# A change to a kernel

A Trainium2 kernel in raw Bass. Each change is traced through the code before it is run; then its result is given, and at the end why.

## The inputs

From the reference program:

~~~python
D_MODEL = 2048
BATCH = 1
SEQ = 256
DEPTH = 1
D_MIX = D_MODEL
D_CONV = D_MIX // 2
CONV_HEADS = 16
D_POOL = D_MIX - D_CONV
POOL_WINDOWS = (2, 4, 8, 16)
N_POOL_GROUPS = len(POOL_WINDOWS)
POOL_GROUP_DIM = D_POOL // N_POOL_GROUPS
CONV_WIDTH = 3
D_IN_PROJ = 3 * D_CONV + D_POOL
D_FF = 4 * D_MODEL
EPS = 1e-6
kernel_name = "hybrid_shortconv_pool_sqrelu_trunk"
_drawn_inputs = setup_inputs
def setup_inputs(seed: int = 0) -> dict:
    key = jax.random.key(seed)
    ks = jax.random.split(key, 12)
    f32 = jnp.float32
    x = jax.random.normal(ks[0], (BATCH, SEQ, D_MODEL), f32)
    w_in = jax.random.normal(ks[1], (DEPTH, D_MODEL, D_IN_PROJ), f32) * D_MODEL ** -0.5
    conv_w = jax.random.normal(ks[2], (DEPTH, CONV_WIDTH, D_CONV), f32) * CONV_WIDTH ** -0.5
    pool_w = jax.random.normal(ks[3], (DEPTH, N_POOL_GROUPS, POOL_GROUP_DIM, POOL_GROUP_DIM), f32) * POOL_GROUP_DIM ** -0.5
    pool_scale = 1.0 + 0.1 * jax.random.normal(ks[4], (DEPTH, D_POOL), f32)
    w_out = jax.random.normal(ks[5], (DEPTH, D_MIX, D_MODEL), f32) * D_MIX ** -0.5
    norm_mix = 1.0 + 0.05 * jax.random.normal(ks[6], (DEPTH, D_MODEL), f32)
    norm_mlp = 1.0 + 0.05 * jax.random.normal(ks[7], (DEPTH, D_MODEL), f32)
    w_up = jax.random.normal(ks[8], (DEPTH, D_MODEL, D_FF), f32) * D_MODEL ** -0.5
    w_down = jax.random.normal(ks[9], (DEPTH, D_FF, D_MODEL), f32) * D_FF ** -0.5
    norm_final = 1.0 + 0.05 * jax.random.normal(ks[10], (D_MODEL,), f32)
    return {"x": x, "w_in": w_in, "conv_w": conv_w, "pool_w": pool_w, "pool_scale": pool_scale,
            "w_out": w_out, "norm_mix": norm_mix, "norm_mlp": norm_mlp, "w_up": w_up,
            "w_down": w_down, "norm_final": norm_final}
def setup_inputs(seed=0):
    import zlib
    import numpy as np
    out = dict(_drawn_inputs(seed))
    spreads = {}
    factors = {}
    for name, (base, spread) in spreads.items():
        noise = np.random.default_rng([zlib.crc32(name.encode()), seed]).standard_normal(out[name].shape)
        drawn = base * np.exp(spread * noise) if base else spread * noise
        out[name] = __import__('jax').numpy.asarray(drawn.astype(out[name].dtype))
    for name, factor in factors.items():
        out[name] = (out[name] * factor).astype(out[name].dtype)
    return out
~~~

## The kernel

This version passes the check below. Parts that the changes do not touch are left out, as marked.

~~~python
import concourse.bass as bass
from concourse import mybir
from contextlib import ExitStack
import numpy as np
D = 2048
S = 256
P = 128
D_CONV = D_POOL = D // 2
WINDOWS = (2, 4, 8, 16)
GROUP = D_POOL // len(WINDOWS)
D_FF = 4 * D
EPS = 1e-6
KT = D // P
NT = 4
BLOCK_COLS = NT * P
CHUNKS = 4
CK = KT // CHUNKS
CHUNK_W = CK * BLOCK_COLS
IN_BLOCKS = (3 * D_CONV + D_POOL) // BLOCK_COLS
OUT_BLOCKS = D // BLOCK_COLS
PARTS = D_FF // D
PART_BLOCKS = 2 * OUT_BLOCKS
FIRST_OUT = IN_BLOCKS
FIRST_UP = FIRST_OUT + OUT_BLOCKS
BLOCKS = FIRST_UP + PARTS * PART_BLOCKS
POOL_JOBS = 2
HALVES = S // P
IN_CROSSES = IN_BLOCKS + POOL_JOBS
POOL_AFTER = 6
PAD = max(WINDOWS) // 2
EDGE = max(WINDOWS)
G_MIX, G_MLP = 0, KT
CONV_W = 2 * KT
POOL_SCALE = CONV_W + 3 * (KT // 2)
EDGE_INV = POOL_SCALE + KT // 2
IDENT = EDGE_INV + len(WINDOWS) * EDGE
PARAMS = IDENT + P
WARM_UP = 12
def turn(n):
    return n if isinstance(n, int) and n < POOL_AFTER else n + POOL_JOBS
def build(nc, x_t, x_rows, w_stream, pool_w, params, g_final, out):
    F32, F32R = mybir.dt.float32, mybir.dt.float32r
    ALU, ACT = mybir.AluOpType, mybir.ActivationFunctionType
    ctx = ExitStack()
    with ctx:
        def sb(name, shape, dt=F32):
            return ctx.enter_context(nc.sbuf_tensor(name, shape, dt))
        def sem(name):
            return ctx.enter_context(nc.semaphore(name))
        w_raw = sb("w_raw", [P, CHUNKS, CHUNK_W])
        w_hi = sb("w_hi", [P, CHUNKS, CHUNK_W], F32R)
        w_lo = sb("w_lo", [P, CHUNKS, CHUNK_W], F32R)
        x = sb("x", [P, HALVES, D])
        act_a = sb("act_a", [P, KT, 2 * S], F32R)
        act_b = sb("act_b", [P, KT, 2 * S], F32R)
        mix_mem = sb("mix_mem", [P, (KT // 2) * (PAD + S) + (KT // 2) * (2 + S)])
        win = sb("win", [P, 2, 2, PAD + S])
        cross = sb("cross", [P, NT, S])
        val = sb("val", [P, NT, S])
# ... lines 60 to 65 left out
        ps = ctx.enter_context(nc.psum_tensor("ps", [P, 2 * NT, 2 * S], F32))
# ... lines 67 to 70 left out
        pool_raw = mix_mem[:, u_at:u_at + CHUNK_W]
        x_feat = mix_mem[:, 0:KT * S].rearrange("p (k s) -> p k s", k=KT)
        g_row = mix_mem[:, 0:D]
        def junk(t):
            return cross[:, 2 * t:2 * t + 2, :]
        def junk_wide(t):
            return act_b[:, 4 * t:4 * t + 4, :]
# ... lines 78 to 87 left out
        raw_loaded = [sem(f"raw_loaded{c}") for c in range(CHUNKS)]
        piece_hi = sem("piece_hi")
        piece_lo = sem("piece_lo")
        hi_ready = sem("hi_ready")
        lo_ready = sem("lo_ready")
        chunk_used = sem("chunk_used")
        cross_ready = sem("cross_ready")
        summed = sem("summed")
# ... lines 96 to 98 left out
        act_ready = sem("act_ready")
        value_ready = sem("value_ready")
# ... lines 101 to 108 left out
        spread = sem("spread")
        inv_rms_ready = sem("inv_rms_ready")
        turned = sem("turned")
        half_done = sem("half_done")
        half_updated = sem("half_updated")
        half_scaled = sem("half_scaled")
        g_loaded = sem("g_loaded")
# ... lines 116 to 131 left out
        out_stored = sem("out_stored")
        def bank_halves(parity, half):
            return ps[:, NT * parity:NT * parity + NT, half * S:(half + 1) * S]
        def turned_tile(j, i):
            at = S * (i % 2)
            return ps[:, NT * (j % 2) + 2 + i // 2, at:at + S]
        def row_banks(parity):
            return ps[:, NT * parity:NT * parity + HALVES, :]
        def x_cols(j):
            return x[:, :, BLOCK_COLS * j:BLOCK_COLS * (j + 1)]
        def hi(a, k0, k1):
            return a[:, k0:k1, 0:S]
        def lo(a, k0, k1):
            return a[:, k0:k1, S:2 * S]
        def col(c):
            return prm[:, c:c + 1]
        def piece(k):
            return slice(BLOCK_COLS * (k % CK), BLOCK_COLS * (k % CK + 1))
        def is_last(k):
            return k % CK == CK - 1
        block = ctx.enter_context(nc.Block())
        @block.sync
        def _(sp):
            def load_x(k0, k1, loaded):
                sp.dma_start(x_feat[:, k0:k1, :], x_t[:, k0:k1, :]).then_inc(loaded, 16)
            def load_chunk(n, c):
                sp.wait_ge(lo_ready, 4 * n + (c - 3))
                sp.dma_start(w_raw[:, c, :], w_stream[bass.ds(4 * n + c, 1), :, :]
                             .rearrange("a p w -> (a p) w")).then_inc(raw_loaded[c], 16)
            for k in range(KT):
                if k == 0:
                    load_x(0, 1, x_first_loaded)
                elif k == 1:
                    load_x(1, CK, x_loaded[0])
                elif k % CK == 0:
                    load_x(k, k + CK, x_loaded[k // CK])
                sp.dma_start(w_raw[:, k // CK, piece(k)], w_stream[k // CK, :, piece(k)])\
                  .then_inc(raw_loaded[k // CK] if is_last(k) else piece_loaded[k], 16)
            load_chunk(1, 0)
            load_chunk(1, 1)
            for t in range(HALVES):
                sp.dma_start(x[:, t, :], x_rows[:, t, :]).then_inc(x_rows_loaded[t], 16)
            load_chunk(1, 2)
            load_chunk(1, 3)
            with sp.Fori(2, BLOCKS) as n:
                for c in range(CHUNKS):
                    load_chunk(n, c)
            def store(t, j, piece_of_out):
                sp.dma_start(out[:, t, BLOCK_COLS * j:BLOCK_COLS * (j + 1)], piece_of_out)\
                  .then_inc(out_stored, 16)
            for t in range(HALVES):
                sp.wait_ge(out_by_dve, 2 * t + 1)
                store(t, 3, last_scaled[:, t, :])
                sp.wait_ge(out_by_act, 2 * t + 1)
                store(t, 0, x[:, t, 0:BLOCK_COLS])
                sp.wait_ge(out_by_dve, 2 * t + 2)
                store(t, 2, x[:, t, 2 * BLOCK_COLS:3 * BLOCK_COLS])
                sp.wait_ge(out_by_act, 2 * t + 2)
                store(t, 1, x[:, t, BLOCK_COLS:2 * BLOCK_COLS])
            sp.wait_ge(out_stored, 16 * HALVES * OUT_BLOCKS)
        @block.gpsimd
        def _(pool):
            pool.memset(ones[:, :], 1.0).then_inc(consts_set, 1)
            pool.memset(win[:, :, :, 0:PAD], 0.0).then_inc(consts_set, 1)
            pool.wait_ge(x_lo_ready, KT)
            pool.memset(v[:, :, 0:PAD], 0.0).then_inc(v_pads_zero, 1)
            pool.wait_ge(pool_w_ready, 1)
            pool.memset(u[:, :, 0:2], 0.0).then_inc(u_pads_zero, 1)
            pool.wait_ge(value_ready, 2)
            pool.dma_start(g_row, g_final[0:1, :].to_broadcast([P, D])).then_inc(g_loaded, 16)
        @block.tensor
        def _(pe):
            def by_hi(bank, weights_hi, act, first):
                return pe.matmul(ps[:, bank, :], weights_hi, act, start=first, stop=False)
            def by_lo(bank, weights_lo, act, last):
                return pe.matmul(ps[:, bank, 0:S], weights_lo, act[:, 0:S], start=False, stop=last)
            def hi_of_chunk(src, c, t):
                for k in range(CK):
                    for nt in range(NT):
# ... lines 211 to 234 left out
            def gemm_block(n, src, half, acts_before=None, norm=None, norm_after=0,
                           before_pool=False, turn_after=None):
                if not (isinstance(n, int) and n < 2):
                    pe.wait_ge(summed, n - 1 if before_pool else turn(n) - 1)
                for c in range(CHUNKS):
                    if acts_before is not None:
                        pe.wait_ge(act_ready, acts_before + (c + 1))
                    pe.wait_ge(hi_ready, 4 * n + (c + 1))
                    hi_of_chunk(src, c, half)
                    if norm is not None and c == norm_after // CK:
                        pe.wait_ge(summed, turn(n))
                        spread_norm(norm)
                    pe.wait_ge(lo_ready, 4 * n + (c + 1))
                    lo_of_chunk(src, c, half).then_inc(chunk_used, 1)
                    if turn_after is not None and c == 0:
                        turn_x(turn_after)
# ... lines 251 to 278 left out
            def row_block(n, parity, acts_before, turn_after=None):
                pe.wait_ge(summed, turn(n) - 1)
                for c in range(CHUNKS):
                    pe.wait_ge(act_ready, acts_before + (c + 1))
                    pe.wait_ge(lo_ready, 4 * n + (c + 1))
                    for k in range(CK):
                        mm = row_products(c, k, parity)
                    mm.then_inc(chunk_used, 1)
                    if turn_after is not None and c == 0:
                        turn_x(turn_after)
# ... lines 289 to 322 left out
            for j in range(OUT_BLOCKS):
                row_block(FIRST_OUT + j, j % 2, 0, turn_after=j - 1 if j else None)
            pe.wait_ge(act_ready, 4 + 3)
            gemm_block(FIRST_UP, act_a, 0, 4, turn_after=3)
            gemm_block(FIRST_UP + 1, act_a, 1, norm=1, norm_after=4)
            pe.wait_ge(inv_rms_ready, 2)
            gemm_block(FIRST_UP + 2, act_a, 0)
            gemm_block(FIRST_UP + 3, act_a, 1)
            def up_pair(n):
                gemm_block(n, act_a, 0)
                gemm_block(n + 1, act_a, 1)
            def down_pair(n, acts_before):
                row_block(n, 0, acts_before)
                row_block(n + 1, 1, acts_before)
            with pe.Fori(0, 2) as i:
                down_pair(2 * i + (FIRST_UP + 4), 8)
            with pe.Fori(1, PARTS - 1) as p:
                with pe.Fori(0, 2) as i:
                    up_pair(2 * i + PART_BLOCKS * p + FIRST_UP)
                with pe.Fori(0, 2) as i:
                    down_pair(2 * i + PART_BLOCKS * p + (FIRST_UP + 4), 4 * p + 8)
            with pe.Fori(0, 2) as i:
                up_pair(2 * i + (BLOCKS - PART_BLOCKS))
            down_pair(BLOCKS - 4, 4 * PARTS + 4)
            row_block(BLOCKS - 2, 0, 4 * PARTS + 4)
            pe.wait_ge(summed, turn(BLOCKS - 1) - 1)
            for t in range(HALVES):
                for c in range(CHUNKS):
                    if t == 0:
                        pe.wait_ge(act_ready, 4 * PARTS + 4 + (c + 1))
                        pe.wait_ge(lo_ready, 4 * (BLOCKS - 1) + (c + 1))
                    for k in range(CK):
                        mm = row_products(c, k, 1, (t,))
                mm.then_inc(half_done, 1)
        @block.scalar
        def _(act):
            act.dma_start(prm[:, :], params[:, :]).then_inc(params_loaded, 16)
            def split(n, c):
                act.wait_ge(raw_loaded[c], 16 * n + 16)
                if not (isinstance(n, int) and n == 0):
                    act.wait_ge(chunk_used, 4 * n + (c - 3))
                act.activation(w_hi[:, c, :], w_raw[:, c, :], ACT.Copy).then_inc(hi_ready, 1)
            def take_cross(t, parity):
                if not (isinstance(t, int) and t == 0):
                    act.wait_ge(summed, t)
                act.activation(cross[:, :, :], bank_halves(parity, 1), ACT.Copy).then_inc(cross_ready, 1)
            def take_block(n, parity):
                act.wait_ge(chunk_used, 4 * n + 4)
                take_cross(turn(n), parity)
            def section(n, before_last=None, parity=1):
                for c in range(CHUNKS - 1):
                    split(n, c)
                if before_last:
                    take_block(n - 1, parity)
                    before_last()
                split(n, CHUNKS - 1)
            def nothing():
                pass
            def act_b_hi(values, k0):
                def go():
                    act.wait_ge(value_ready, values)
                    act.activation(hi(act_b, k0, k0 + NT), val[:, :, :], ACT.Copy)\
                       .then_inc(act_hi_ready, 1)
                return go
# ... lines 387 to 390 left out
            def square_rows(j, before):
                for t in range(HALVES):
                    square_half(t, j, before + t + 1)
            def root(r, t0, t1):
                act.wait_ge(mean_ready, r + 1)
                act.activation(tok_root[:, t0:t1], tok_mean[:, t0:t1], ACT.Sqrt)\
                   .then_inc(root_ready, 1)
            def take_spread(r):
                act.wait_ge(spread, r + 1)
                act.activation(inv_rms[:, :], ps[:, 0, 0:S], ACT.Copy).then_inc(inv_rms_ready, 1)
# ... lines 401 to 472 left out
                                       scale=col(G_MLP + NT * j + i))
                a.then_inc(act_hi_ready, 1)
            root(1, 0, HALVES)
            def weights(n):
                for c in range(CHUNKS):
                    split(n, c)
            def up_down(n, p):
                for j in range(3):
                    section(n + (1 + j), act_b_hi(4 * p + (3 + j), NT * j), j % 2)
                section(n + 4, act_b_hi(4 * p + 6, NT * 3), 1)
                for j in range(3):
                    weights(n + (5 + j))
            n = FIRST_UP
            weights(n + 1)
            take_block(n, 0)
            take_spread(1)
            act_b_hi(3, 0)()
            for j in range(1, 4):
                section(n + (1 + j), act_b_hi(3 + j, NT * j), j % 2)
            for j in range(3):
                weights(n + (5 + j))
            with act.Fori(1, PARTS) as p:
                n = PART_BLOCKS * p + FIRST_UP
                weights(n)
                up_down(n, p)
            for j in range(3):
                act.wait_ge(summed, turn(BLOCKS - 4 + j) + 1)
                square_rows(j, HALVES * (1 + OUT_BLOCKS + j))
            for t in range(HALVES):
                act.wait_ge(half_updated, t + 1)
# ... lines 503 to 509 left out
        def _(dve):
            def split(n, c):
                dve.wait_ge(hi_ready, 4 * n + (c + 1))
                dve.tensor_tensor(out=w_lo[:, c, :], in0=w_raw[:, c, :],
                                  in1=w_hi[:, c, :].bitcast(F32), op=ALU.subtract)\
                   .then_inc(lo_ready, 1)
            def add_halves(t, parity, crosses):
                dve.wait_ge(cross_ready, crosses)
                dve.tensor_tensor(out=val[:, :, :], in0=bank_halves(parity, 0),
                                  in1=cross[:, :, :], op=ALU.add).then_inc(summed, 1)
                dve.wait_ge(summed, t + 1)
            def section(n, before_last, parity, crosses):
                for c in range(CHUNKS - 1):
                    split(n, c)
                add_halves(turn(n - 1), parity, crosses)
                before_last()
                split(n, CHUNKS - 1)
# ... lines 527 to 531 left out
            def row_section(n, parity, j):
                for c in range(CHUNKS - 1):
                    split(n, c)
                add_rows(n - 1, parity, j)
                split(n, CHUNKS - 1)
            def by_token():
                return inv_rms[:, None, :].to_broadcast([P, NT, S])
            def times_inv_rms(count, to):
                dve.tensor_tensor(out=to, in0=val[:, :, :], in1=by_token(), op=ALU.mult)\
                   .then_inc(normed, 1)
                dve.wait_ge(normed, count)
            def lo_of_val(count, k0):
                dve.wait_ge(act_hi_ready, count)
                dve.tensor_tensor(out=lo(act_b, k0, k0 + NT), in0=val[:, :, :],
                                  in1=hi(act_b, k0, k0 + NT).bitcast(F32), op=ALU.subtract)\
                   .then_inc(act_ready, 1)
                dve.wait_ge(act_ready, count)
# ... lines 549 to 552 left out
            def sum_squares(r, t0, t1, first, count):
                dve.wait_ge(ssq_ready, count)
                dve.tensor_reduce(out=tok_sum[:, t0:t1], in_=ssq[:, t0:t1, 0:OUT_BLOCKS],
                                  axis=mybir.AxisListType.X, op=ALU.add).then_inc(ssq_summed, 1)
                dve.wait_ge(ssq_summed, first)
# ... lines 558 to 572 left out
            def spread_rms(r):
                token_rms(r, 0, HALVES, ssq[:, :, 0] if r == 0 else tok_sum)
                for t in range(HALVES):
                    dve.tensor_scalar(diag[:, t, :], prm[:, IDENT:IDENT + P], r_tok[:, t:t + 1], None,
                                      op0=ALU.mult).then_inc(diag_ready, 1)
# ... lines 578 to 651 left out
                def go():
                    if j == 0:
                        dve.wait_ge(u_pads_zero, 1)
                    uj = u[:, NT * j:NT * j + NT, 2:2 + S]
                    times_inv_rms(3 + 2 * j, uj)
                    dve.tensor_tensor(out=uj, in0=uj, in1=by_token(), op=ALU.mult)\
                       .then_inc(normed, 1)
# ... lines 659 to 677 left out
                def go():
                    take_xt(j)
                    convolve(j)
                return go
            def b_block(j):
                def go():
                    times_inv_rms(7 + j, val[:, :, :])
                    dve.tensor_tensor(out=val[:, :, :], in0=val[:, :, :],
                                      in1=conv[:, NT * j:NT * j + NT, PAD:PAD + S], op=ALU.mult)\
                       .then_inc(value_ready, 1)
                    dve.wait_ge(value_ready, j + 1)
                    lo_of_val(3 + j, 8 + NT * j)
# ... lines 690 to 716 left out
            for j in range(OUT_BLOCKS):
                row_section(FIRST_OUT + 1 + j, j % 2, j)
                dve.wait_ge(act_hi_ready, 4 + j + 1)
                for i in range(NT):
                    op = lo_of_scaled(act_a[:, NT * j + i, :], turned_tile(j, i), G_MLP + NT * j + i)
                op.then_inc(act_ready, 1)
            sum_squares(1, 0, HALVES, 1, HALVES * (1 + OUT_BLOCKS))
            spread_rms(1)
            def up(p, j):
                def go():
                    times_inv_rms(4 * p + (9 + j), val[:, :, :])
                    dve.scalar_tensor_tensor(out=val[:, :, :], in0=val[:, :, :], scalar=0.0,
                                             in1=val[:, :, :], op0=ALU.max, op1=ALU.mult)\
                       .then_inc(value_ready, 1)
                    dve.wait_ge(value_ready, 4 * p + (3 + j))
                    lo_of_val(4 * p + (9 + j), NT * j)
                return go
            n = FIRST_UP
            for c in range(CHUNKS):
                split(n + 1, c)
            add_halves(turn(n), 0, IN_CROSSES + 1)
            dve.wait_ge(inv_rms_ready, 2)
            up(0, 0)()
            for j in range(1, 4):
                section(n + (1 + j), up(0, j), j % 2, IN_CROSSES + j + 1)
            for j in range(3):
                row_section(n + (5 + j), j % 2, j)
            with dve.Fori(1, PARTS) as p:
                n = PART_BLOCKS * p + FIRST_UP
                row_section(n, 1, 3)
                for j in range(4):
                    section(n + (1 + j), up(p, j), j % 2, 4 * p + (IN_CROSSES + j + 1))
                for j in range(3):
                    row_section(n + (5 + j), j % 2, j)
            dve.wait_ge(g_loaded, 16)
            for j in range(3):
                dve.wait_ge(ssq_ready, HALVES * (1 + OUT_BLOCKS + j + 1))
                gj = g_row[:, None, BLOCK_COLS * j:BLOCK_COLS * (j + 1)].to_broadcast([P, HALVES, BLOCK_COLS])
                dve.tensor_tensor(out=x_cols(j), in0=x_cols(j), in1=gj, op=ALU.mult)\
                   .then_inc(x_times_g, 1)
            dve.wait_ge(x_times_g, 3)
            for t in range(HALVES):
                xt = x[:, t, 3 * BLOCK_COLS:D]
                dve.wait_ge(half_done, t + 1)
                dve.tensor_tensor(out=xt, in0=ps[:, NT + t, :], in1=xt, op=ALU.add)\
                   .then_inc(half_updated, 1)
                dve.wait_ge(half_updated, t + 1)
                y = last_scaled[:, t, :]
# ... lines 765 to 773 left out
def blocks_of(w, order):
    w = w.reshape(CHUNKS, CK, P, -1, BLOCK_COLS)[:, :, :, order]
    return w.transpose(3, 0, 2, 1, 4).reshape(len(order) * CHUNKS, P, CHUNK_W)
def kernel(x, w_in, conv_w, pool_w, pool_scale, w_out, norm_mix, norm_mlp, w_up, w_down, norm_final):
    import concourse.bacc as bacc
    from concourse.bass_utils import run_bass_kernel_spmd
    x, w_in, conv_w, pool_w, pool_scale, w_out, norm_mix, norm_mlp, w_up, w_down, norm_final = (
        np.asarray(a) for a in (x, w_in, conv_w, pool_w, pool_scale, w_out, norm_mix, norm_mlp,
                                w_up, w_down, norm_final))
    def tiles(a):
        return a.reshape(-1, P).T
    stream = [blocks_of(w_in[0], [6, 7, 2, 3, 4, 5, 0, 1])]
    stream.append(blocks_of(np.concatenate([w_out[0][D_CONV:], w_out[0][:D_CONV]]), [0, 1, 2, 3]))
    for p in range(PARTS):
        stream.append(blocks_of(w_up[0][:, D * p:D * (p + 1)], [0, 1, 2, 3]))
        stream.append(blocks_of(w_down[0][D * p:D * (p + 1)], [0, 1, 2, 3]))
    edge_inv = np.array([[1.0 / min(t + 1, w) for t in range(EDGE)] for w in WINDOWS], np.float32)
    arrays = {
        "x_t": np.ascontiguousarray(x[0].T.reshape(KT, P, S).transpose(1, 0, 2)),
        "x_rows": np.ascontiguousarray(x[0].reshape(HALVES, P, D).transpose(1, 0, 2)),
        "w_stream": np.concatenate(stream),
        "pool_w": np.ascontiguousarray(
            pool_w[0].reshape(len(WINDOWS), 2, P, GROUP).transpose(2, 0, 1, 3).reshape(P, CHUNK_W)),
        "params": np.ascontiguousarray(np.concatenate(
            [tiles(norm_mix[0]), tiles(norm_mlp[0]),
# ... lines 799 to 805 left out
    ins = [nc.dram_tensor(name, a.shape, F32, kind="ExternalInput").ap() for name, a in arrays.items()]
    out = nc.dram_tensor("out", (P, HALVES, D), F32, kind="ExternalOutput").ap()
# ... lines 808 to 812 left out
~~~

## The check

Each version is built for the chip and then run in the instruction-level simulator with its race detector on. The run must end, and the outputs must be finite and agree with the reference within bounds. A version can fail by a data race, a semaphore race, a deadlock, NaN or inf, wrong values, a read of memory that it has not written, or a refusal by the build. The simulator fills memory that was never written with NaN and refuses most reads of bytes that still belong to an earlier tile.

## Change 1, to the kernel above

~~~diff
--- before.py
+++ after.py
@@ -18,11 +18,24 @@
 CHUNK_W = CK * BLOCK_COLS
 IN_BLOCKS = (3 * D_CONV + D_POOL) // BLOCK_COLS
 OUT_BLOCKS = D // BLOCK_COLS
-PARTS = D_FF // D
-PART_BLOCKS = 2 * OUT_BLOCKS
 FIRST_OUT = IN_BLOCKS
 FIRST_UP = FIRST_OUT + OUT_BLOCKS
-BLOCKS = FIRST_UP + PARTS * PART_BLOCKS
+UPS = D_FF // BLOCK_COLS
+LEAD = 2
+SEVENS = UPS - LEAD
+SLICES = UPS // 2
+UP_AT = (0, 3, 6, 8)
+A11_B11, S5_T1, N3_B22, N6_T2, S7_T3, A12_B21, A22_T4 = 1, 2, 4, 5, 7, 9, 10
+STEPS = 11
+FIRST_ITEM = CHUNKS * FIRST_UP
+FIRST_SEVEN = FIRST_ITEM + CHUNKS * LEAD
+FIRST_PLAIN = FIRST_SEVEN + STEPS * SEVENS
+PLAINS = 8
+PLAIN_OF = ((0, 0, 0), (0, 0, 1), (0, 1, 0), (0, 1, 1), (1, 0, 0), (1, 1, 0), (1, 0, 1), (1, 1, 1))
+PLAIN_RAW = (2, 0, 3, 1)
+A11, S7, S5, N6, N3, A12, A22, A21 = range(8)
+QUADS = 7
+FOLDS = 7
 POOL_JOBS = 2
 HALVES = S // P
 IN_CROSSES = IN_BLOCKS + POOL_JOBS
@@ -36,9 +49,13 @@
 IDENT = EDGE_INV + len(WINDOWS) * EDGE
 PARAMS = IDENT + P
 WARM_UP = 12
+def up_item(t, c):
+    return FIRST_ITEM + CHUNKS * t + c if t < LEAD else FIRST_SEVEN + STEPS * (t - LEAD) + UP_AT[c]
+def term_item(d, term):
+    return FIRST_SEVEN + STEPS * d + term
 def turn(n):
     return n if isinstance(n, int) and n < POOL_AFTER else n + POOL_JOBS
-def build(nc, x_t, x_rows, w_stream, pool_w, params, g_final, out):
+def build(nc, x_t, x_rows, w_stream, w_quads, pool_w, params, g_final, out):
     F32, F32R = mybir.dt.float32, mybir.dt.float32r
     ALU, ACT = mybir.AluOpType, mybir.ActivationFunctionType
     ctx = ExitStack()
@@ -71,6 +88,11 @@
         pool_raw = mix_mem[:, u_at:u_at + CHUNK_W]
         x_feat = mix_mem[:, 0:KT * S].rearrange("p (k s) -> p k s", k=KT)
         g_row = mix_mem[:, 0:D]
+        sums = (mix_mem[:, 0:CHUNK_W], mix_mem[:, CHUNK_W:2 * CHUNK_W])
+        quads = act_b[:, :, :].rearrange("p (g a) s -> p g (a s)", g=8)\
+                              .rearrange("p g (k s) -> p g k s", k=CK)
+        held = win[:, :, :, 0:S].rearrange("p a b s -> p (a b) s")
+        part_0, part_1, part_2 = cross[:, :, 0:P], cross[:, :, P:S], val[:, :, 0:P]
         def junk(t):
             return cross[:, 2 * t:2 * t + 2, :]
         def junk_wide(t):
@@ -109,6 +131,17 @@
         spread = sem("spread")
         inv_rms_ready = sem("inv_rms_ready")
         turned = sem("turned")
+        sum_base_loaded = [sem(f"sum_base_loaded{e}") for e in range(2)]
+        t1_added = sem("t1_added")
+        t2_added = sem("t2_added")
+        t3_added = sem("t3_added")
+        t4_added = sem("t4_added")
+        squared = sem("squared")
+        part_ready = sem("part_ready")
+        quad_hi_ready = sem("quad_hi_ready")
+        quad_ready = sem("quad_ready")
+        folded = sem("folded")
+        rows_added = sem("rows_added")
         half_done = sem("half_done")
         half_updated = sem("half_updated")
         half_scaled = sem("half_scaled")
@@ -137,6 +170,22 @@
             return ps[:, NT * (j % 2) + 2 + i // 2, at:at + S]
         def row_banks(parity):
             return ps[:, NT * parity:NT * parity + HALVES, :]
+        def quad_hi_of(g):
+            return quads[:, g, :, 0:P]
+        def quad_lo_of(g):
+            return quads[:, g, :, P:2 * P]
+        def quad_count(s, g):
+            if s == SLICES - 1:
+                return QUADS * s + {A11: 1, A21: 2, A12: 3, A22: 4}[g]
+            return QUADS * s + g + 1
+        def up_values(t):
+            return val if t % 2 else held
+        def x_quad(d, t, n):
+            at = BLOCK_COLS * (2 * (d % 2) + n)
+            return x[:, t, at:at + BLOCK_COLS]
+        def plain_raw(f):
+            slot = PLAIN_RAW[f % 4]
+            return slot, FIRST_UP + LEAD + (SEVENS if slot == 3 else 2 * SEVENS) + f // 4
         def x_cols(j):
             return x[:, :, BLOCK_COLS * j:BLOCK_COLS * (j + 1)]
         def hi(a, k0, k1):
@@ -173,9 +222,38 @@
                 sp.dma_start(x[:, t, :], x_rows[:, t, :]).then_inc(x_rows_loaded[t], 16)
             load_chunk(1, 2)
             load_chunk(1, 3)
-            with sp.Fori(2, BLOCKS) as n:
+            with sp.Fori(2, FIRST_UP + LEAD) as n:
                 for c in range(CHUNKS):
                     load_chunk(n, c)
+            def load_up(t, c, before):
+                sp.wait_ge(lo_ready, before + 1)
+                sp.dma_start(w_raw[:, c % 2, :], w_stream[CHUNKS * (FIRST_UP + t) + c, :, :])\
+                  .then_inc(raw_loaded[c % 2], 16)
+            def load_quad(to, d, n, before, loaded):
+                sp.wait_ge(lo_ready, before + 1)
+                sp.dma_start(to, w_quads[4 * d + n, :, :]).then_inc(loaded, 16)
+            sp.wait_ge(value_ready, 2)
+            for t in range(LEAD, UPS):
+                d = t - LEAD
+                lead = d == 0
+                load_quad(sums[d % 2], d, 1, up_item(1, 0) if d < 2 else term_item(d - 2, A22_T4),
+                          sum_base_loaded[d % 2])
+                load_up(t, 0, up_item(1, 0) if lead else up_item(t - 1, 2))
+                load_quad(w_raw[:, 3, :], d, 3, up_item(1, 3) if lead else term_item(d - 1, S7_T3),
+                          raw_loaded[3])
+                load_up(t, 1, up_item(1, 1) if lead else up_item(t - 1, 3))
+                load_quad(w_raw[:, 2, :], d, 0, up_item(1, 2) if lead else term_item(d - 1, A12_B21),
+                          raw_loaded[2])
+                load_up(t, 2, up_item(t, 0))
+                load_quad(w_raw[:, 2, :], d, 2, term_item(d, A11_B11), raw_loaded[2])
+                load_up(t, 3, up_item(t, 1))
+            before = (term_item(SEVENS - 1, A12_B21), up_item(UPS - 1, 2),
+                      term_item(SEVENS - 1, S7_T3), up_item(UPS - 1, 3))
+            for f in range(PLAINS):
+                slot, _ = plain_raw(f)
+                d, k, n = PLAIN_OF[f]
+                load_quad(w_raw[:, slot, :], SEVENS + d, 2 * k + n,
+                          before[f] if f < 4 else FIRST_PLAIN + f - 4, raw_loaded[slot])
             def store(t, j, piece_of_out):
                 sp.dma_start(out[:, t, BLOCK_COLS * j:BLOCK_COLS * (j + 1)], piece_of_out)\
                   .then_inc(out_stored, 16)
@@ -197,7 +275,14 @@
             pool.memset(v[:, :, 0:PAD], 0.0).then_inc(v_pads_zero, 1)
             pool.wait_ge(pool_w_ready, 1)
             pool.memset(u[:, :, 0:2], 0.0).then_inc(u_pads_zero, 1)
-            pool.wait_ge(value_ready, 2)
+            def add_quad(to, d, n, after, added):
+                pool.wait_ge(lo_ready, after + 1)
+                pool.dma_start(to, w_quads[4 * d + n, :, :], accum_op=ALU.add).then_inc(added, 16)
+            for d in range(SEVENS):
+                add_quad(sums[d % 2], d, 3, term_item(d, S5_T1), t2_added)
+                add_quad(w_raw[:, 3, :], d, 1, term_item(d, N3_B22), t3_added)
+                add_quad(sums[d % 2], d, 2, term_item(d, N6_T2), t4_added)
+            pool.wait_ge(lo_ready, term_item(SEVENS - 2, A22_T4) + 1)
             pool.dma_start(g_row, g_final[0:1, :].to_broadcast([P, D])).then_inc(g_loaded, 16)
         @block.tensor
         def _(pe):
@@ -326,34 +411,91 @@
             gemm_block(FIRST_UP, act_a, 0, 4, turn_after=3)
             gemm_block(FIRST_UP + 1, act_a, 1, norm=1, norm_after=4)
             pe.wait_ge(inv_rms_ready, 2)
-            gemm_block(FIRST_UP + 2, act_a, 0)
-            gemm_block(FIRST_UP + 3, act_a, 1)
-            def up_pair(n):
-                gemm_block(n, act_a, 0)
-                gemm_block(n + 1, act_a, 1)
-            def down_pair(n, acts_before):
-                row_block(n, 0, acts_before)
-                row_block(n + 1, 1, acts_before)
-            with pe.Fori(0, 2) as i:
-                down_pair(2 * i + (FIRST_UP + 4), 8)
-            with pe.Fori(1, PARTS - 1) as p:
-                with pe.Fori(0, 2) as i:
-                    up_pair(2 * i + PART_BLOCKS * p + FIRST_UP)
-                with pe.Fori(0, 2) as i:
-                    down_pair(2 * i + PART_BLOCKS * p + (FIRST_UP + 4), 4 * p + 8)
-            with pe.Fori(0, 2) as i:
-                up_pair(2 * i + (BLOCKS - PART_BLOCKS))
-            down_pair(BLOCKS - 4, 4 * PARTS + 4)
-            row_block(BLOCKS - 2, 0, 4 * PARTS + 4)
-            pe.wait_ge(summed, turn(BLOCKS - 1) - 1)
+            def up_chunk(t, c):
+                g = up_item(t, c)
+                if c == 0:
+                    pe.wait_ge(summed, turn(FIRST_UP) + (1 if t == LEAD else t))
+                pe.wait_ge(hi_ready, g + 1)
+                for k in range(CK):
+                    for nt in range(NT):
+                        at = BLOCK_COLS * k + P * nt
+                        by_hi(nt, w_hi[:, g % 4, at:at + P], act_a[:, CK * c + k, :],
+                              c == 0 and k == 0)
+                pe.wait_ge(lo_ready, g + 1)
+                for k in range(CK):
+                    for nt in range(NT):
+                        at = BLOCK_COLS * k + P * nt
+                        mm = by_lo(nt, w_lo[:, g % 4, at:at + P], act_a[:, CK * c + k, :],
+                                   c == CHUNKS - 1 and k == CK - 1)
+                mm.then_inc(chunk_used, 1)
+            def weights_of(of, g, k):
+                return of[:, g % 4, BLOCK_COLS * k:BLOCK_COLS * (k + 1)]
+            def term(d, which, quad, bank, first):
+                g = term_item(d, which)
+                pe.wait_ge(quad_ready, quad_count(d // 2, quad))
+                pe.wait_ge(hi_ready, g + 1)
+                to = ps[:, bank, :]
+                for k in range(CK):
+                    pe.matmul(to, quads[:, quad, k, 0:P], weights_of(w_hi, g, k),
+                              start=first and k == 0, stop=False, skip_group_check=not first)
+                    pe.matmul(to, quads[:, quad, k, P:2 * P], weights_of(w_hi, g, k),
+                              start=False, stop=False, skip_group_check=not first)
+                pe.wait_ge(lo_ready, g + 1)
+                for k in range(CK):
+                    mm = pe.matmul(to, quads[:, quad, k, 0:P], weights_of(w_lo, g, k),
+                                   start=False, stop=k == CK - 1, skip_group_check=not first)
+                mm.then_inc(chunk_used, 1)
+            for t in range(LEAD, UPS):
+                d = t - LEAD
+                up_chunk(t, 0)
+                if d == 0:
+                    pe.wait_ge(summed, turn(FIRST_UP) + LEAD)
+                else:
+                    pe.wait_ge(folded, FOLDS * d)
+                term(d, A11_B11, A11, NT, True)
+                term(d, S5_T1, S5, NT + 1, True)
+                up_chunk(t, 1)
+                pe.wait_ge(folded, FOLDS * d + 2)
+                term(d, N3_B22, N3, NT + 1, False)
+                term(d, N6_T2, N6, NT, False)
+                up_chunk(t, 2)
+                pe.wait_ge(folded, FOLDS * d + 4)
+                term(d, S7_T3, S7, NT, False)
+                up_chunk(t, 3)
+                term(d, A12_B21, A12, NT + 2, True)
+                pe.wait_ge(folded, FOLDS * d + 5)
+                term(d, A22_T4, A22, NT, False)
+            def plain(f, halves, done):
+                g = FIRST_PLAIN + f
+                d, k2, n = PLAIN_OF[f]
+                bank = (6, 4, 0, 2)[2 * d + n]
+                of_half = ((A11, A21), (A12, A22))[k2]
+                pe.wait_ge(hi_ready, g + 1)
+                pe.wait_ge(lo_ready, g + 1)
+                for k in range(CK):
+                    for i, (at, of) in enumerate(((0, w_hi), (P, w_hi), (0, w_lo))):
+                        for t in halves:
+                            mm = pe.matmul(ps[:, bank + t, :], quads[:, of_half[t], k, at:at + P],
+                                           weights_of(of, g, k), start=k2 == 0 and k == 0 and i == 0,
+                                           stop=k2 == 1 and k == CK - 1 and i == 2)
+                if done:
+                    mm.then_inc(chunk_used, 1)
+                return mm
+            last_slice = SLICES - 1
+            pe.wait_ge(quad_ready, quad_count(last_slice, A21))
+            pe.wait_ge(folded, FOLDS * SEVENS - 1)
+            plain(0, range(HALVES), True)
+            pe.wait_ge(folded, FOLDS * SEVENS)
+            plain(1, range(HALVES), True)
+            pe.wait_ge(quad_ready, quad_count(last_slice, A22))
+            plain(2, range(HALVES), True)
+            plain(3, range(HALVES), True)
+            pe.wait_ge(summed, turn(FIRST_UP) + UPS)
+            plain(4, range(HALVES), True)
+            plain(5, range(HALVES), True)
             for t in range(HALVES):
-                for c in range(CHUNKS):
-                    if t == 0:
-                        pe.wait_ge(act_ready, 4 * PARTS + 4 + (c + 1))
-                        pe.wait_ge(lo_ready, 4 * (BLOCKS - 1) + (c + 1))
-                    for k in range(CK):
-                        mm = row_products(c, k, 1, (t,))
-                mm.then_inc(half_done, 1)
+                plain(6, (t,), False)
+                plain(7, (t,), False).then_inc(half_done, 1)
         @block.scalar
         def _(act):
             act.dma_start(prm[:, :], params[:, :]).then_inc(params_loaded, 16)
@@ -473,30 +615,99 @@
                                        scale=col(G_MLP + NT * j + i))
                 a.then_inc(act_hi_ready, 1)
             root(1, 0, HALVES)
-            def weights(n):
-                for c in range(CHUNKS):
-                    split(n, c)
-            def up_down(n, p):
-                for j in range(3):
-                    section(n + (1 + j), act_b_hi(4 * p + (3 + j), NT * j), j % 2)
-                section(n + 4, act_b_hi(4 * p + 6, NT * 3), 1)
-                for j in range(3):
-                    weights(n + (5 + j))
-            n = FIRST_UP
-            weights(n + 1)
-            take_block(n, 0)
+            def hi_of(g, raw):
+                act.wait_ge(chunk_used, g - 3)
+                act.activation(w_hi[:, g % 4, :], raw, ACT.Copy).then_inc(hi_ready, 1)
+            def up_hi(t, c):
+                loads = FIRST_UP + LEAD + 2 * (t - LEAD) + c // 2 + 1
+                act.wait_ge(raw_loaded[c % 2], 16 * loads)
+                hi_of(up_item(t, c), w_raw[:, c % 2, :])
+            def take_up(t):
+                act.wait_ge(chunk_used, up_item(t, CHUNKS - 1) + 1)
+                if t >= 3:
+                    act.wait_ge(quad_ready, quad_count((t - 3) // 2, N3))
+                act.wait_ge(summed, turn(FIRST_UP) + t)
+                banks = bank_halves(1 if t == 1 else 0, 1)
+                act.activation(cross[:, :, :], banks, ACT.Copy).then_inc(cross_ready, 1)
+            def square_up(t):
+                act.wait_ge(value_ready, 2 + t + 1)
+                to = up_values(t)
+                act.activation(to[:, :, :], to[:, :, :], ACT.Square).then_inc(squared, 1)
+            def quad_hi(s, g, src, last_term):
+                if s:
+                    act.wait_ge(chunk_used, term_item(2 * s - 1, last_term) + 1)
+                act.activation(quad_hi_of(g), src, ACT.Copy).then_inc(quad_hi_ready, 1)
+            for c in range(CHUNKS):
+                split(FIRST_UP + 1, c)
+            take_up(0)
             take_spread(1)
-            act_b_hi(3, 0)()
-            for j in range(1, 4):
-                section(n + (1 + j), act_b_hi(3 + j, NT * j), j % 2)
+            square_up(0)
+            act.wait_ge(squared, 1)
+            quad_hi(0, A11, held[:, :, 0:P], None)
+            act.wait_ge(part_ready, 1)
+            quad_hi(0, S7, part_2, None)
+            parts = 1
+            for t in range(LEAD, UPS):
+                d, s = t - LEAD, (t - LEAD) // 2
+                folding = d % 2 == 0
+                up_hi(t, 0)
+                take_up(t - 1)
+                act.wait_ge(raw_loaded[2], 16 * (FIRST_UP + LEAD + 2 * d + 1))
+                hi_of(term_item(d, A11_B11), w_raw[:, 2, :])
+                square_up(t - 1)
+                act.wait_ge(t1_added, d + 1)
+                hi_of(term_item(d, S5_T1), sums[d % 2])
+                if folding:
+                    act.wait_ge(part_ready, parts + 1)
+                    quad_hi(s, S5, part_0, S5_T1)
+                up_hi(t, 1)
+                if folding:
+                    act.wait_ge(part_ready, parts + 2)
+                    quad_hi(s, N6, part_1, N6_T2)
+                act.wait_ge(raw_loaded[3], 16 * (FIRST_UP + LEAD + d + 1))
+                hi_of(term_item(d, N3_B22), w_raw[:, 3, :])
+                if folding:
+                    act.wait_ge(part_ready, parts + 3)
+                    quad_hi(s, N3, part_0, N3_B22)
+                    parts += 3
+                act.wait_ge(t2_added, 16 * (d + 1))
+                hi_of(term_item(d, N6_T2), sums[d % 2])
+                if folding:
+                    act.wait_ge(squared, t)
+                    quad_hi(s, A12, val[:, :, 0:P], A12_B21)
+                    quad_hi(s, A22, val[:, :, P:S], A22_T4)
+                else:
+                    act.wait_ge(squared, t)
+                    quad_hi(s + 1, A11, held[:, :, 0:P], A11_B11)
+                up_hi(t, 2)
+                act.wait_ge(t3_added, 16 * (d + 1))
+                hi_of(term_item(d, S7_T3), w_raw[:, 3, :])
+                up_hi(t, 3)
+                act.wait_ge(raw_loaded[2], 16 * (FIRST_UP + LEAD + 2 * d + 2))
+                hi_of(term_item(d, A12_B21), w_raw[:, 2, :])
+                act.wait_ge(t4_added, 16 * (d + 1))
+                hi_of(term_item(d, A22_T4), sums[d % 2])
+                if not folding and s + 1 < SLICES - 1:
+                    act.wait_ge(part_ready, parts + 1)
+                    quad_hi(s + 1, S7, part_2, S7_T3)
+                    parts += 1
+                elif not folding:
+                    quad_hi(s + 1, A21, held[:, :, P:S], A22_T4)
+            def plain_hi(f):
+                slot, loads = plain_raw(f)
+                act.wait_ge(raw_loaded[slot], 16 * (loads + 1))
+                hi_of(FIRST_PLAIN + f, w_raw[:, slot, :])
+            plain_hi(0)
+            take_up(UPS - 1)
+            plain_hi(1)
+            square_up(UPS - 1)
+            act.wait_ge(squared, UPS)
+            quad_hi(SLICES - 1, A12, val[:, :, 0:P], A12_B21)
+            quad_hi(SLICES - 1, A22, val[:, :, P:S], A22_T4)
+            for f in range(2, PLAINS):
+                plain_hi(f)
             for j in range(3):
-                weights(n + (5 + j))
-            with act.Fori(1, PARTS) as p:
-                n = PART_BLOCKS * p + FIRST_UP
-                weights(n)
-                up_down(n, p)
-            for j in range(3):
-                act.wait_ge(summed, turn(BLOCKS - 4 + j) + 1)
+                act.wait_ge(rows_added, j + 1)
                 square_rows(j, HALVES * (1 + OUT_BLOCKS + j))
             for t in range(HALVES):
                 act.wait_ge(half_updated, t + 1)
@@ -722,32 +933,126 @@
                 op.then_inc(act_ready, 1)
             sum_squares(1, 0, HALVES, 1, HALVES * (1 + OUT_BLOCKS))
             spread_rms(1)
-            def up(p, j):
-                def go():
-                    times_inv_rms(4 * p + (9 + j), val[:, :, :])
-                    dve.scalar_tensor_tensor(out=val[:, :, :], in0=val[:, :, :], scalar=0.0,
-                                             in1=val[:, :, :], op0=ALU.max, op1=ALU.mult)\
-                       .then_inc(value_ready, 1)
-                    dve.wait_ge(value_ready, 4 * p + (3 + j))
-                    lo_of_val(4 * p + (9 + j), NT * j)
-                return go
-            n = FIRST_UP
+            def lo_of(g, raw):
+                dve.wait_ge(hi_ready, g + 1)
+                dve.tensor_tensor(out=w_lo[:, g % 4, :], in0=raw, in1=w_hi[:, g % 4, :].bitcast(F32),
+                                  op=ALU.subtract).then_inc(lo_ready, 1)
+            def up_lo(t, c):
+                lo_of(up_item(t, c), w_raw[:, c % 2, :])
+            def add_up(t):
+                to = up_values(t)
+                dve.wait_ge(cross_ready, IN_CROSSES + t + 1)
+                dve.tensor_tensor(out=to[:, :, :], in0=bank_halves(1 if t == 1 else 0, 0),
+                                  in1=cross[:, :, :], op=ALU.add).then_inc(summed, 1)
+                dve.wait_ge(summed, turn(FIRST_UP) + t + 1)
+                dve.wait_ge(inv_rms_ready, 2)
+                dve.scalar_tensor_tensor(out=to[:, :, :], in0=to[:, :, :], scalar=0.0, in1=by_token(),
+                                         op0=ALU.max, op1=ALU.mult).then_inc(value_ready, 1)
+            def quad_lo(s, g, src):
+                dve.wait_ge(quad_hi_ready, quad_count(s, g))
+                dve.tensor_tensor(out=quad_lo_of(g), in0=src, in1=quad_hi_of(g).bitcast(F32),
+                                  op=ALU.subtract).then_inc(quad_ready, 1)
+                dve.wait_ge(quad_ready, quad_count(s, g))
+            def fold(d, i, term, bank, t, n, op):
+                dve.wait_ge(chunk_used, term_item(d, term) + 1)
+                if FOLDS * d + i > 1:
+                    dve.wait_ge(folded, FOLDS * d + i - 1)
+                to = x_quad(d, t, n)
+                dve.tensor_tensor(out=to, in0=to, in1=ps[:, bank, :], op=op).then_inc(folded, 1)
+            parts = [0]
+            def made(op):
+                op.then_inc(part_ready, 1)
+                parts[0] += 1
+                dve.wait_ge(part_ready, parts[0])
+            def make_s7():
+                made(dve.tensor_tensor(out=part_2, in0=held[:, :, 0:P], in1=held[:, :, P:S],
+                                       op=ALU.subtract))
             for c in range(CHUNKS):
-                split(n + 1, c)
-            add_halves(turn(n), 0, IN_CROSSES + 1)
-            dve.wait_ge(inv_rms_ready, 2)
-            up(0, 0)()
-            for j in range(1, 4):
-                section(n + (1 + j), up(0, j), j % 2, IN_CROSSES + j + 1)
-            for j in range(3):
-                row_section(n + (5 + j), j % 2, j)
-            with dve.Fori(1, PARTS) as p:
-                n = PART_BLOCKS * p + FIRST_UP
-                row_section(n, 1, 3)
-                for j in range(4):
-                    section(n + (1 + j), up(p, j), j % 2, 4 * p + (IN_CROSSES + j + 1))
-                for j in range(3):
-                    row_section(n + (5 + j), j % 2, j)
+                split(FIRST_UP + 1, c)
+            add_up(0)
+            dve.wait_ge(squared, 1)
+            make_s7()
+            quad_lo(0, A11, held[:, :, 0:P])
+            for t in range(LEAD, UPS):
+                d, s = t - LEAD, (t - LEAD) // 2
+                folding = d % 2 == 0
+                if d:
+                    fold(d - 1, 5, S7_T3, NT, 1, 1, ALU.subtract)
+                if folding:
+                    quad_lo(s, S7, part_2)
+                up_lo(t, 0)
+                add_up(t - 1)
+                dve.wait_ge(raw_loaded[2], 16 * (FIRST_UP + LEAD + 2 * d + 1))
+                dve.wait_ge(sum_base_loaded[d % 2], 16 * (d // 2 + 1))
+                dve.tensor_tensor(out=sums[d % 2], in0=sums[d % 2], in1=w_raw[:, 2, :], op=ALU.add)\
+                   .then_inc(t1_added, 1)
+                lo_of(term_item(d, A11_B11), w_raw[:, 2, :])
+                dve.wait_ge(squared, t)
+                if folding:
+                    made(dve.tensor_tensor(out=part_0, in0=val[:, :, P:S], in1=held[:, :, P:S],
+                                           op=ALU.subtract))
+                if d:
+                    fold(d - 1, 6, A12_B21, NT + 2, 0, 0, ALU.add)
+                dve.wait_ge(t1_added, d + 1)
+                lo_of(term_item(d, S5_T1), sums[d % 2])
+                if folding:
+                    quad_lo(s, S5, part_0)
+                    made(dve.scalar_tensor_tensor(out=part_1, in0=held[:, :, 0:P], scalar=-1.0,
+                                                  in1=part_0, op0=ALU.mult, op1=ALU.subtract))
+                if d:
+                    fold(d - 1, 7, A22_T4, NT, 1, 0, ALU.add)
+                up_lo(t, 1)
+                if folding:
+                    quad_lo(s, N6, part_1)
+                    made(dve.scalar_tensor_tensor(out=part_0, in0=part_1, scalar=-1.0,
+                                                  in1=val[:, :, 0:P], op0=ALU.mult, op1=ALU.subtract))
+                elif s + 1 < SLICES - 1:
+                    make_s7()
+                lo_of(term_item(d, N3_B22), w_raw[:, 3, :])
+                if folding:
+                    quad_lo(s, N3, part_0)
+                fold(d, 1, A11_B11, NT, 0, 0, ALU.add)
+                lo_of(term_item(d, N6_T2), sums[d % 2])
+                if folding:
+                    quad_lo(s, A12, val[:, :, 0:P])
+                    quad_lo(s, A22, val[:, :, P:S])
+                else:
+                    quad_lo(s + 1, A11, held[:, :, 0:P])
+                fold(d, 2, S5_T1, NT + 1, 1, 1, ALU.subtract)
+                up_lo(t, 2)
+                lo_of(term_item(d, S7_T3), w_raw[:, 3, :])
+                fold(d, 3, N3_B22, NT + 1, 0, 1, ALU.subtract)
+                up_lo(t, 3)
+                fold(d, 4, N6_T2, NT, 0, 1, ALU.subtract)
+                lo_of(term_item(d, A12_B21), w_raw[:, 2, :])
+                lo_of(term_item(d, A22_T4), sums[d % 2])
+            def plain_lo(f):
+                lo_of(FIRST_PLAIN + f, w_raw[:, plain_raw(f)[0], :])
+            def add_rows_of(j, f, bank):
+                dve.wait_ge(chunk_used, FIRST_PLAIN + f + 1)
+                dve.tensor_tensor(out=x_cols(j), in0=ps[:, bank:bank + HALVES, :], in1=x_cols(j),
+                                  op=ALU.add).then_inc(rows_added, 1)
+            last_slice = SLICES - 1
+            fold(SEVENS - 1, 5, S7_T3, NT, 1, 1, ALU.subtract)
+            quad_lo(last_slice, A21, held[:, :, P:S])
+            plain_lo(0)
+            add_up(UPS - 1)
+            plain_lo(1)
+            fold(SEVENS - 1, 6, A12_B21, NT + 2, 0, 0, ALU.add)
+            dve.wait_ge(squared, UPS)
+            quad_lo(last_slice, A12, val[:, :, 0:P])
+            quad_lo(last_slice, A22, val[:, :, P:S])
+            plain_lo(2)
+            fold(SEVENS - 1, 7, A22_T4, NT, 1, 0, ALU.add)
+            plain_lo(3)
+            plain_lo(4)
+            plain_lo(5)
+            dve.wait_ge(folded, FOLDS * SEVENS)
+            add_rows_of(0, 2, 6)
+            plain_lo(6)
+            add_rows_of(1, 3, 4)
+            plain_lo(7)
+            add_rows_of(2, 5, 0)
             dve.wait_ge(g_loaded, 16)
             for j in range(3):
                 dve.wait_ge(ssq_ready, HALVES * (1 + OUT_BLOCKS + j + 1))
@@ -758,7 +1063,7 @@
             for t in range(HALVES):
                 xt = x[:, t, 3 * BLOCK_COLS:D]
                 dve.wait_ge(half_done, t + 1)
-                dve.tensor_tensor(out=xt, in0=ps[:, NT + t, :], in1=xt, op=ALU.add)\
+                dve.tensor_tensor(out=xt, in0=ps[:, 2 + t, :], in1=xt, op=ALU.add)\
                    .then_inc(half_updated, 1)
                 dve.wait_ge(half_updated, t + 1)
                 y = last_scaled[:, t, :]
@@ -784,14 +1089,14 @@
         return a.reshape(-1, P).T
     stream = [blocks_of(w_in[0], [6, 7, 2, 3, 4, 5, 0, 1])]
     stream.append(blocks_of(np.concatenate([w_out[0][D_CONV:], w_out[0][:D_CONV]]), [0, 1, 2, 3]))
-    for p in range(PARTS):
-        stream.append(blocks_of(w_up[0][:, D * p:D * (p + 1)], [0, 1, 2, 3]))
-        stream.append(blocks_of(w_down[0][D * p:D * (p + 1)], [0, 1, 2, 3]))
+    stream.append(blocks_of(w_up[0], list(range(UPS))))
+    quads = w_down[0].reshape(SLICES, 2, CK, P, 2, 2, BLOCK_COLS).transpose(0, 4, 1, 5, 3, 2, 6)
     edge_inv = np.array([[1.0 / min(t + 1, w) for t in range(EDGE)] for w in WINDOWS], np.float32)
     arrays = {
         "x_t": np.ascontiguousarray(x[0].T.reshape(KT, P, S).transpose(1, 0, 2)),
         "x_rows": np.ascontiguousarray(x[0].reshape(HALVES, P, D).transpose(1, 0, 2)),
         "w_stream": np.concatenate(stream),
+        "w_quads": np.ascontiguousarray(quads.reshape(4 * UPS, P, CHUNK_W)),
         "pool_w": np.ascontiguousarray(
             pool_w[0].reshape(len(WINDOWS), 2, P, GROUP).transpose(2, 0, 1, 3).reshape(P, CHUNK_W)),
         "params": np.ascontiguousarray(np.concatenate(
~~~

### Trace

**1. Hunks, in order.**
- Constants: UPS=16, SEVENS=14, SLICES=8, FIRST_UP=12, FIRST_ITEM=48, FIRST_SEVEN=56, FIRST_PLAIN=210. `PARTS` and `BLOCKS` go.
- Aliases: `sums` over `mix_mem`, `quads` over `act_b`, `held` over `win`, `part_0/1` over `cross`, `part_2` over `val`.
- New semaphores and index helpers.
- SP: static loads, slots 0/1 for up weights, 2/3 for quads.
- Pool: accumulating DMAs into `sums` and `w_raw[3]`; `g_row` load moved later.
- PE: up chunks in banks 0-3, seven terms in banks 4-6, eight plain products.
- ACT and DVE: matching hi/lo splits, folds, quads, final rows in `ps[2+t]`.
- Host: `w_quads`, passed in the order `build` takes it.

**2. Is the algebra right?** Let Q=A22-A21. The parts are S7=A11-A21, S5=Q, N6=-A11-Q, N3=A11+Q-A12. The weights are T1=B11+B12, T2=T1+B22, T3=B22+B12, T4=T2+B21.
- C12 = -Q·T1 - N3·B22 - A11·B11 + (A11+Q)·T2 = A11·B12 + A12·B22.
- C22 = -Q·T1 - (A11·B11 + N6·T2 + S7·T3) = A21·B12 + A22·B22.
- C21 = A11·B11 + N6·T2 + S7·T3 + A22·T4 = A21·B11 + A22·B21.
- C11 comes from folds 1 and 6.

The fold signs match each. The host transpose gives index 4(2s+dh)+2k2+n, agreeing with `4 * d + n` and with `x_quad`. `max(v,0)*inv_rms` followed by Square equals the former squared ReLU, inv_rms being positive.

**3. Item order.** ACT, DVE and PE all go up0, A11, S5, up1, N3, N6, up2, S7, up3, A12, A22, local numbers 0 to 10. The first is 56 and the last 209; plains are 210-217. `hi_of` waits `chunk_used >= g-3`, so item g-4, the slot's previous user, is finished. `lo_of` inherits that through `hi_ready`.

**4. Raw loads.** After 14 blocks each `raw_loaded` is 224.
- Slot 0 at t=2 waits counts 15 and 17-1=16 for c=0 and c=2; `c // 2 + 1` yields these.
- Slot 2 gives 14+2d+1 and +2; slot 3 gives 14+d+1. At d=13 they end at 42 and 28.
- `plain_raw` returns 42, 42, 28, 42, and +1 is waited: 43, 43, 29, 43. The second trip adds one.

Could B21 overwrite B11 while the T1 add reads it? Its load waits lo of A11_B11, issued on DVE behind the add. The Trainium skill's PSUM page calls the VectorE queue strict FIFO, and that same operation's increment comes at its completion. The next use of slot 3 waits lo of S7_T3, hence after the T3 accumulation landed.

**5. Sums.** `mix_mem` has 8·264+8·258=4176 columns; 4096 are used. Base load d waits lo of A22_T4(d-2), and d=0,1 wait item 52 plus `value_ready` 2, behind the mixing work. T2 is added after lo of S5_T1, T4 after lo of N6_T2, and each hi waits 16(d+1). Only one DMA per such semaphore is in flight. The DMA skill page requires accumulation from GpSimd, and the earlier access's semaphore to be waited; both hold. `g_row` shares `sums[0]`, last used at d=12, and its load waits exactly that item.

**6. Up banks.** At t=2 PE needs summed 15 (add_up(0)) and `inv_rms_ready` 2, so bank 0 is free of the spread read. At t=3 it needs 17, add_up(2)'s count. At t=15 it needs 29. Term A11 at d=0 waits summed 16, so banks 4-7 from up block 1 are read. Cross counts are 11+t, right after the ten earlier ones.

**7. Term banks.** Bank 4: A11 start, fold 1; N6 after folded 7d+2; fold 4; S7 after 7d+4; fold 5; A22 after 7d+5; fold 7. Bank 5: S5, fold 2, then N3 accumulates, fold 3. Bank 6: A12, fold 6. The next A11 waits folded 7(d+1). Only the opening term uses start, and each bank has its own group, so no written bit is lost. ACT reads banks 0-3 while folds read 4-6.

**8. Parts and quads, d=0 and d=1.** Initial counts: A11 is 1, S7 is 2 after the first fold trip starts; S5, N6, N3, A12, A22 reach 7. Is `part_0` overwritten by N3 too early? `quad_lo(s, S5, part_0)` waits its ACT copy and then its own completion. Does take_up(2), which has no quad wait, clobber `cross`? It waits `chunk_used` 65, and PE passed N3_B22 (waiting quad_ready 5) earlier, so the parts were consumed. At d=1 `held` is up block 2; S7 is made in `val[:, :, 0:P]` after A12 of slice 0 had both copies. It is split at the start of d=2, before add_up(3) rewrites `val`.

**9. Reuse of quads.** `quad_hi(s + 1, A11, ...)` waits term 2s+1=d, the last reader of that slice. S7 waits S7_T3(d). In-place Square is fenced by value_ready 3+t and squared t+1. `quads` is [P,8,4,256], hi and lo written as F32R.

**10. Deadlock, middle trip d=2.** DVE reaches fold 7(d-1) after lo S5 and the part_1 operation, needing only ACT items 0-2, whose slots wait on previous-trip items. PE A11(d) then runs, releasing N6's hi. Fold 2 needs S5, already split; N3 needs fold 2; up3's hi needs N3; fold 4 needs N6. A22's hi needs up2. Fold 5 stands first in the next DVE trip, so PE A22(d) is released. SP and Pool waits increase in item order. No cycle is found.

**11. Tail.** At d=13 A11 makes quad count 50; A21 needs PE A22_T4(13), released by fold 5 issued before `quad_lo(last_slice, A21, ...)`; count 51. A12 and A22 give 52 and 53. Plain 0 in bank 6 waits 97 folds, plain 1 in bank 4 waits 98, plain 4 in bank 0 waits summed 30. Plain 7's hi needs item 213, plain 3. Plains 6 and 7 add no `chunk_used`, and nothing later needs it. Rows 0-2 read banks 6, 4, 0; the last reads `ps[:, 2 + t, :]`, separate banks per half.

**12. Omitted lines.** `square_half`, the definition of `last_scaled`, and any leftover use of the removed constants are unseen, so nothing rests on them. Same-engine reads after writes (add_up, folds, parts) each have a printed wait.

**13. Weighing.** No fault was found. The riskiest access is the accumulating DMA into slots shared by ACT, DVE and SP, closed by `pool.wait_ge(lo_ready, after + 1)` and the `t2/t3/t4_added` waits. The second is `cross` holding parts, closed by the `chunk_used` wait in `take_up`. The version is expected to pass.

Verdict before the run: it passes the check (chance of passing: 87 in 100).

### Result

The version passed the check. It also gave the right result on a Trainium2 chip.

## Why change 1 passed

A near version deadlocked:

~~~text
DeadlockException: Deadlock detected!
simulate(): machine quiescent with 9 timeline(s) still parked — deadlock:
  Core 0: DVE waits for ACT, ACT waits for PE, PE waits for DVE.
  The program has branches, so an instruction said to be still to come may never run.
  Core 0: DVE is stuck at I-7286 (EventSemaphore, just before kernel.py:946): inv_rms_ready (Sem149) is 1 and must be >= 2. ACT I-6140 (Activation, kernel.py:543) would add 1, but ACT is stuck at it.
  Core 0: ACT is stuck at I-6140 (Activation, kernel.py:543): spread (Sem148) is 1 and must be >= 2. PE I-2070 (Matmult, kernel.py:340) would add 1, but comes 2 instructions after I-2068, where PE is stuck.
[cut]
~~~

From that version to this one:

~~~diff
--- before.py
+++ after.py
@@ -185,7 +185,6 @@
             return x[:, t, at:at + BLOCK_COLS]
         def plain_raw(f):
-            return PLAIN_RAW[f % 4], {2: CHUNKS * 0 + FIRST_UP + LEAD + 2 * SEVENS,
-                                      3: FIRST_UP + LEAD + SEVENS}.get(
-                                          PLAIN_RAW[f % 4], FIRST_UP + LEAD + 2 * SEVENS) + f // 4
+            slot = PLAIN_RAW[f % 4]
+            return slot, FIRST_UP + LEAD + (SEVENS if slot == 3 else 2 * SEVENS) + f // 4
         def x_cols(j):
             return x[:, :, BLOCK_COLS * j:BLOCK_COLS * (j + 1)]
@@ -439,11 +438,11 @@
                 for k in range(CK):
                     pe.matmul(to, quads[:, quad, k, 0:P], weights_of(w_hi, g, k),
-                              start=first and k == 0, stop=False)
+                              start=first and k == 0, stop=False, skip_group_check=not first)
                     pe.matmul(to, quads[:, quad, k, P:2 * P], weights_of(w_hi, g, k),
-                              start=False, stop=False)
+                              start=False, stop=False, skip_group_check=not first)
                 pe.wait_ge(lo_ready, g + 1)
                 for k in range(CK):
                     mm = pe.matmul(to, quads[:, quad, k, 0:P], weights_of(w_lo, g, k),
-                                   start=False, stop=k == CK - 1)
+                                   start=False, stop=k == CK - 1, skip_group_check=not first)
                 mm.then_inc(chunk_used, 1)
             for t in range(LEAD, UPS):
@@ -947,4 +946,5 @@
                                   in1=cross[:, :, :], op=ALU.add).then_inc(summed, 1)
                 dve.wait_ge(summed, turn(FIRST_UP) + t + 1)
+                dve.wait_ge(inv_rms_ready, 2)
                 dve.scalar_tensor_tensor(out=to[:, :, :], in0=to[:, :, :], scalar=0.0, in1=by_token(),
                                          op0=ALU.max, op1=ALU.mult).then_inc(value_ready, 1)
@@ -970,5 +970,4 @@
             for c in range(CHUNKS):
                 split(FIRST_UP + 1, c)
-            dve.wait_ge(inv_rms_ready, 2)
             add_up(0)
             dve.wait_ge(squared, 1)
~~~

The change could most easily have broken at the start-up handoff. In `gemm_block(FIRST_UP + 1, act_a, 1, norm=1, norm_after=4)`, PE waits `pe.wait_ge(summed, turn(n))` before `spread_norm(norm)`. With n = 13 that is 15, the count given by `add_up(0)`: turn(12) + 1. ACT's `take_spread(1)` waits for that spread, and only then makes `inv_rms_ready` 2. So DVE must publish `summed` before it waits for `inv_rms_ready`.

Here `add_up` does the `tensor_tensor` with `.then_inc(summed, 1)` first. `dve.wait_ge(inv_rms_ready, 2)` stands after it, just ahead of the operation that reads `by_token()`.

The near version put that wait before `add_up(0)`. Its message shows DVE stuck with `inv_rms_ready` at 1. ACT is stuck at I-6140 with `spread` at 1. PE is parked at I-2068, two instructions before the Matmult I-2070. The message does not name PE's wait; it is likely `summed` at 15. The rule comes from the code and the message: an engine cannot wait for a result that depends on its own later increment. The two lines that move the wait account for the cure of the deadlock.

The trace in hindsight. The forecast was right. One printed sentence is false, though harmless: step 10 says that "SP and Pool waits increase in item order". SP waits for `up_item(t - 1, 1)` at the end of one trip and then, for the base load of the next, for `term_item(d - 2, A22_T4)`, a lower item; Pool waits for N6_T2 of d=13 (item 204) and then for A22_T4 of d=12 (item 198). A lower item is already reached when its turn comes, so these steps back block nothing. The recounts hold: plain loads 42, 42, 28, 42, folded 97 and 98, summed 15, 17 and 29, quad counts 50 to 53. Step 6 came nearest to the deciding place, pairing summed 15 with `inv_rms_ready` 2. It used them only for bank 0 and never asked whether `spread_norm` for block 13 needs `add_up(0)` first. Step 10 began its deadlock walk at d=2, after the start-up cycle had to be excluded, so "No cycle is found" did not cover it. The result settles that doubt and those step 12 left on omitted lines, for this check.

To carry over. When a change rewrites how a loop is entered, trace the first handoff across all engines: a wait moved ahead of an operation must not need a result that another engine makes only after that operation's own increment.
